# A change to a kernel

A Trainium2 kernel in raw Bass. Each change is traced through the code before it is run; then its result is given, and at the end why.

## The inputs

From the reference program:

~~~python
D_MODEL = 1024
BATCH = 1
SEQ = 512
DEPTH = 2
DEC_BATCH = 8
DEC_SEQ = 1
PAST_LEN = 2048
PAGE_SIZE = 128
N_MIXERS = 2
N_MLA_LAYERS = (DEPTH + 1) // 2
N_POOL_LAYERS = DEPTH // 2
EPS = 1e-6
N_HEADS = 8
QK_NOPE_DIM = 128
QK_ROPE_DIM = 64
V_HEAD_DIM = 128
Q_LORA_RANK = 384
KV_LORA_RANK = 256
CACHE_ROW = KV_LORA_RANK + QK_ROPE_DIM
ROPE_THETA = 10000.0
ATTN_SCALE = (QK_NOPE_DIM + QK_ROPE_DIM) ** -0.5
Q_BLOCK = 128
POOL_WINDOWS = (2, 4, 8, 16)
POOL_GROUPS = len(POOL_WINDOWS)
POOL_GROUP_DIM = D_MODEL // POOL_GROUPS
POOL_STATE_LEN = max(POOL_WINDOWS) - 1
PEER_HEADS = 8
PEER_N_KEYS = 128
PEER_N_EXPERTS = PEER_N_KEYS * PEER_N_KEYS
PEER_TOPK = 16
PEER_QUERY_DIM = 256
PEER_HALF = PEER_QUERY_DIM // 2
PEER_BLOCK = 128
PAGE_POOL_NUM = 5
PAGE_POOL_DEN = 4
kernel_name = 'hybrid_mla_pool_peer_adaln_step'
~~~

## The kernel

This version passes the check below. Parts that the changes do not touch are left out, as marked.

~~~python
from contextlib import ExitStack
import numpy as np
import concourse.bass as bass
from concourse import mybir
F32 = mybir.dt.float32
U32 = mybir.dt.uint32
I32 = mybir.dt.int32
ALU = mybir.AluOpType
ACT = mybir.ActivationFunctionType
AX_X = mybir.AxisListType.X
P = 128
D = 1024
DC = D // P
SEQ = 512
NT = SEQ // P
NS = 8
NC = NS + 1
PAST = 2048
PAGE = 128
NPG = PAST // PAGE
DEPTH = 2
EPS = 1e-6
NH = 8
NOPE, ROPE, VD = 128, 64, 128
QH = NOPE + ROPE
QL, KL = 384, 256
QLC, KLC = QL // P, KL // P
ROW = KL + ROPE
# ... lines 29 to 31 left out
GD = D // 4
STATE = 15
PH = 8
NK = 128
TOPK = 16
PEER_HALF = 128
NQ = PH * 2
KK = PH * TOPK
# ... lines 40 to 42 left out
ADA = 6 * D
def shape_constants():
    inv = (10000.0 ** (-np.arange(0, ROPE, 2) / ROPE)).astype(np.float32)
    pos = np.concatenate([np.arange(SEQ), np.full(NS, PAST)]).astype(np.float32)
# ... lines 47 to 59 left out
    band = np.zeros((P, 4, 4, P), np.float32)
# ... lines 61 to 69 left out
def decoder_step(nc, T, O):
    ctx = ExitStack()
    with ctx:
# ... lines 73 to 75 left out
        def sem(name):
            if name not in sems:
                sems[name] = ctx.enter_context(nc.semaphore(name))
            return sems[name]
        ada_rows = nc.dram_tensor("ada_rows", (DEPTH, NC, ADA), F32, kind="Internal").ap()
        W = 11904
        x_tok = sb("x_tok", [P, NT + 1, D])
        big = sb("big", [P, 16384])
        ring = sb("ring", [P, 8, D])
        mod_mix = sb("mod_mix", [P, 3, D])
        mod_smp = sb("mod_smp", [P, 3, D])
        hT = sb("hT", [P, DC * P])
        hbuf = sb("hbuf", [P, 3, D])
        work = sb("work", [P, W])
        small = sb("small", [P, 3 * P + NS + 2 * TOPK])
        tiny = sb("tiny", [P, 64])
        newton = sb("newton", [P, 48])
        ones = sb("ones", [P, P])
        ident = small[:, 0:P]
# ... lines 95 to 99 left out
        pos = [0]
        def region(base, size, total):
            o = pos[0]
            pos[0] += size
            assert pos[0] <= total, (pos[0], total)
# ... lines 105 to 112 stand in the diff
        w_out = ring[:, :, :]
        pos[0] = 0
        knT = region(work, NH * SEQ, W).rearrange("p (h n) -> p h n", h=NH)
        krT = region(work, SEQ, W)
        rows = region(work, (NT + 1) * ROW, W).rearrange("p (t n) -> p t n", t=NT + 1)
        latT = region(work, KLC * P, W).rearrange("p (c n) -> p c n", c=KLC)
# ... lines 119 to 124 left out
        ctxT = region(work, KLC * P, W)
        rot = sb("rot", [P, 2, ROPE])
        spare = mod_smp[:, :, :].rearrange("p m n -> p (m n)")
        gain_all = spare[:, 0:ZW + QH + NOPE]
        sq = spare[:, ZW + QH + NOPE:ZW + QH + NOPE + NH * QH]
        ks = hbuf[:, 1, :]
# ... lines 131 to 146 stand in the diff
        cact = hbuf[:, 2, 0:DC * NC].rearrange("p (c n) -> p c n", c=DC)
        def ada_bias(l):
            return work[0:NC, 0:ADA] if l == 0 else ring[0:NC, 0:6, :].rearrange("p a n -> p (a n)")
        q_abs = keep[:, 0:128].rearrange("p (c m) -> p c m", c=KLC)
        q_rot = keep[0:ROPE, 128:192]
        s_own = keep[0:1, 192:256]
        pages = sb("pages", [1, NS * NPG], mybir.dt.int32)
        pos[0] = 0
        mod_ffn = region(work, 3 * D, W).rearrange("p (m n) -> p m n", m=3)
        keysT = region(work, NQ * NK, W)
        shared = region(work, 5 * 2 * NK + 2 * D, W)
        q_tok, qT, sco, cand, hits = (shared[:, i * 2 * NK:(i + 1) * 2 * NK] for i in range(5))
        gain, mixed = shared[:, 10 * NK:10 * NK + D], shared[:, 10 * NK + D:10 * NK + 2 * D]
# ... lines 160 to 168 left out
        expert = [region(work, KK, W) for _ in range(2)]
        gate = [region(work, KK, W) for _ in range(2)]
        turn = region(work, 2 * GRP, W).bitcast(U32).rearrange("p (b j) -> p b j", b=2)
        dots = region(work, GRP, W)
        acts = region(work, GRP, W)
        wts = region(work, GRP, W)
        diag = region(work, GRP * P, W).rearrange("p (j n) -> p j n", j=GRP)
# ... lines 176 to 186 stand in the diff
        STEPS = KK // GRP
        SSTEPS = PH // GRP
        before = [0]
        for _, t in units:
            before.append(before[-1] + (STEPS if t < NT else SSTEPS))
        FREE = 2 * GRP
        ybank = lambda u: pb[4 + u % 2 * 2:6 + u % 2 * 2]
# ... lines 194 to 196 left out
        class Turns:
            def __init__(self, eng, own):
                self.eng, self.own, self.n, self.given = eng, own, {}, {}
            def next(self, name, unit=1, times=1):
                self.n[name] = self.n.get(name, 0) + unit * times
                self.eng.wait_ge(sem(name), self.n[name])
            def done(self, ins, name=None):
                name = name or self.own
                self.given[name] = self.given.get(name, 0) + 1
                ins.then_inc(sem(name), 1)
# ... lines 207 to 213 stand in the diff
        def _(sp):
            w = Turns(sp, "sp")
            def ld(dst, src, name):
                sp.dma_start(dst, src).then_inc(sem(name), 16)
            ld(small[:, :], T["small"], "consts_in")
            ld(hbuf[:, 0, 0:DC * NC].rearrange("p (c n) -> p c n", c=DC), T["cT"].rearrange("(c p) n -> p c n", p=P), "c_in")
            ld(pages[:, :], T["page_table"].rearrange("(a s) g -> a (s g)", a=1), "table_in")
# ... lines 221 to 226 left out
            for l in range(DEPTH):
                for j in range(ADA // 512):
                    i = l * (ADA // 512) + j
                    if i >= 4:
                        sp.wait_ge(sem("ada_ps"), i - 3)
# ... lines 232 to 237 left out
                    if i >= 2:
                        sp.wait_ge(sem("ada_row"), i - 1)
                        store_ada(i - 2)
            for i in (2 * ADA // 512 - 2, 2 * ADA // 512 - 1):
                sp.wait_ge(sem("ada_row"), i + 1)
                store_ada(i)
            for j in range(2):
                sp.wait_ge(sem(f"ada_out{j}"), 16 * (ADA // 512))
            def mods(dst, l, first, who, n, norm, gain_=hT):
                for m, k in ((0, 1), (1, 0), (2, 2)):
                    cols = slice((first + k) * D, (first + k + 1) * D)
                    src = ada_rows[l, NC - 1, cols].partition_broadcast(n) if who == "prompt" else ada_rows[l, 0:NS, cols]
                    ld(dst[0:n, m, :], src, "mods_in")
                ld(gain_[0:n, :], norm.partition_broadcast(n), "mods_in")
            sp.wait_ge(sem("ada_ps"), 2 * ADA // 512)
# ... lines 253 to 259 left out
            sp.wait_ge(sem("ada_row"), 2 * ADA // 512)
# ... lines 261 to 266 left out
            for n_, t in enumerate(mla_order):
# ... lines 268 to 274 left out
                else:
                    ld(O["rows_s"].rearrange("l b s n -> (l b s) n"), rows[0:NS, NT, :], "rows_out")
                    w.next("own_ready")
                    ld(own_dram, tiny[0:NS, 40:48], "own_out")
            w.next("qk_norm")
            for t in range(NT):
                w.next("x_mixed")
            sp.wait_ge(sem("rows_out"), 16 * (NT + 1))
            sp.wait_ge(sem("own_out"), 16)
            ld(s_own, own_dram.rearrange("(a s) h -> a (s h)", a=1), "own_in")
# ... lines 285 to 324 stand in the diff
                        ld(O["y_p"][0, (t - 1) * P:t * P, :], x_tok[:, t - 1, :], "y_out")
            w.next("x_routed")
            ld(O["y_s"].rearrange("b s d -> (b s) d"), x_tok[0:NS, NT, :], "y_out")
            sp.wait_ge(sem("y_out"), 16 * (NT + 1))
        @block.tensor
        def _(pe):
            w = Turns(pe, "pe")
            mm = pe.matmul
# ... lines 333 to 349 left out
            for i, t in enumerate(mla_order):
# ... lines 351 to 378 left out
                if t < NT:
# ... lines 380 to 416 left out
                    last.then_inc(sem("mix_ps"), 1)
                else:
                    for h in range(NH):
                        pe.transpose(pb[6][:, h * NS:(h + 1) * NS], q3[:, h, 0:NOPE], ident[0:n, 0:n])
                        last = pe.transpose(pb[7][0:ROPE, h * NS:(h + 1) * NS], q3[:, h, NOPE:QH], ident[0:n, 0:n])
                    last.then_inc(sem("qkT_ps"), 1)
                    w.next("qkT_ready")
                    for c in range(KLC):
                        for h in range(NH):
                            last = mm(pb[2][:, (c * NH + h) * NS:(c * NH + h + 1) * NS], w_ukT[:, h, c * P:(c + 1) * P],
                                      qnT[:, h * NS:(h + 1) * NS], start=True, stop=True)
# ... lines 428 to 471 stand in the diff
                    last = mm(pb[0][:, h * NS:(h + 1) * NS], w_uv[:, c, h * VD:(h + 1) * VD], ctx_s[:, c, h, :],
                              start=(c == 0), stop=(c == KLC - 1))
            last.then_inc(sem("o_ps"), 1)
            w.next("o_ready")
            for b in range(2):
                for h in range(NH):
                    last = mm(pb[6 + b][0:NS, :], oT_s[:, h * NS:(h + 1) * NS], w_out[:, h, b * 512:(b + 1) * 512],
                              start=(h == 0), stop=(h == NH - 1))
            last.then_inc(sem("mix_ps"), 1)
            def pool(t):
# ... lines 482 to 508 stand in the diff
                t = units[v][1]
                n = tokens(t)
                w.next("h_ready")
                for c in range(DC):
                    k = c if n == NS else c % 4
                    last = pe.transpose(pb[3 if c // 4 or n == NS else 0][:, k * n:k * n + n], hbuf[0:n, v % 3, c * P:(c + 1) * P],
                                        ident[0:n, 0:n])
                last.then_inc(sem("peer_hT_ps"), 1)
            def queries(v, h, first=False):
                n = tokens(units[v][1])
# ... lines 519 to 525 stand in the diff
                              start=(c == 0), stop=(c == DC - 1))
                last.then_inc(sem("q_ps"), 1)
            def queries_T(v, h):
                n = tokens(units[v][1])
                pe.wait_ge(sem("q_ready"), first_head(v, h) + 1)
                if n == NS:
                    pe.sem_inc(sem("wait_done"), 1)
# ... lines 533 to 542 left out
            def expert_turn(u, k):
                n = tokens(units[u][1])
                for j in range(GRP):
                    pe.wait_ge(sem("diag_set"), k * GRP + (before[u] * GRP + GRP + j + 1))
                    pe.wait_ge(sem(f"v_in{j}"), k * 16 + (before[u] + 1) * 16)
                    for half in range(2):
                        last = mm(ybank(u)[half][0:n, :], diag[:, j, 0:n], ring[:, GRP + j, half * 512:(half + 1) * 512],
                                  start=False, stop=False, skip_group_check=True)
                    last.then_inc(sem("v_used"), 1)
            def open_y(u):
                n = tokens(units[u][1])
# ... lines 554 to 564 stand in the diff
                    for k in range(4):
                        if u is not None:
                            expert_turn(u, h * 4 + k)
                        if not last:
                            (lambda: queries(v, h + 1), lambda: queries_T(v, h + 1), lambda: key_scores(v, h + 1), lambda: None)[k]()
                        elif nxt is not None:
# ... lines 571 to 575 left out
                head(PH - 1, True)
                if u is not None:
                    close_y(u)
                if nxt is not None:
                    key_scores(nxt, 0)
            pe.sem_inc(sem("v_used"), FREE)
# ... lines 582 to 589 stand in the diff
                    key_scores(u, 0)
                    route(u, None, u + 1)
                if t < NT:
                    route(u + 1, u, u + 2 if t + 2 <= NT else None)
                else:
                    w.next("route_done")
                    for half in range(2):
# ... lines 597 to 605 left out
        def _(act):
            w = Turns(act, "act_step")
            def copy(out, in_, name=None):
                w.done(act.activation(out, in_, ACT.Copy), name)
# ... lines 610 to 618 left out
            for t in mla_order:
# ... lines 620 to 654 left out
                for h in range(NH):
# ... lines 656 to 658 left out
                    copy(pT[:, 0:keys], pb[2][:, 0:keys], "pT_ready")
                    w.next("cT_ps")
                    copy(ctxT[:, :], pb[3][:, 0:256], "cT_ready")
                w.next("o_ps")
# ... lines 663 to 685 stand in the diff
                n = tokens(units[v][1])
                w.next("peer_hT_ps")
                if n == P:
                    copy(hT[:, 0:512], pb[0][:, :])
                    copy(hT[:, 512:1024], pb[3][:, :], "peer_hT_ready")
                else:
                    copy(hT[:, 0:DC * NS], pb[3][:, 0:DC * NS], "peer_hT_ready")
            def copy_queries(v, h):
                n = tokens(units[v][1])
                act.wait_ge(sem("q_ps"), first_head(v, h) + 1)
                act.activation(q_tok[0:n, :], pb[0][0:n, 0:2 * NK], ACT.Copy).then_inc(sem("q_ready"), 1)
# ... lines 697 to 700 left out
            def copy_scores(v, h):
# ... lines 702 to 704 left out
                act.activation(sco[0:n, :], pb[2][0:n, 0:2 * NK], ACT.Copy).then_inc(sem("sco_ready"), 1)
# ... lines 706 to 719 left out
            def route(v, u, nxt):
# ... lines 721 to 730 left out
                with act.Fori(0, PH - 1) as h:
                    head(h, False)
                head(PH - 1, True)
                if nxt is not None:
                    copy_scores(nxt, 0)
            for u, (l, t) in enumerate(units):
                if t == 0:
# ... lines 738 to 748 stand in the diff
                    copy_scores(u, 0)
                    route(u, None, u + 1)
                if t < NT:
                    route(u + 1, u, u + 2 if t + 2 <= NT else None)
                else:
                    w.next("lane_ps")
                    for half in range(2):
# ... lines 756 to 759 left out
        def _(pool):
            nc.gpsimd.memset(ones[:, :], 1.0).then_inc(sem("ones_set"), 1)
            for u, (l, t) in enumerate(units):
                pool.wait_ge(sem("expert_set"), u + 1)
                if u == 0:
                    pool.wait_ge(sem("mix_ps"), NT + 1)
                with pool.Fori(0, (before[u + 1] - before[u]) // 2) as r:
                    for half in range(2):
                        base = before[u] + half
                        pool.wait_ge(sem("u_used"), r * 2 * GRP + (base * GRP + GRP))
                        pool.sem_inc(sem("slot_turn"), 1)
                        pool.wait_ge(sem("v_used"), r * 2 * GRP + (base * GRP + GRP))
                        pool.sem_inc(sem("slot_turn"), 1)
                        src = expert[u % 2].bitcast(U32) if t < NT else e_lane
                        pool.tensor_copy(turn[:, half, :], src[:, bass.ds(r * 2 * GRP + half * GRP, GRP)]).then_inc(sem("turn_set"), 1)
                        pool.wait_ge(sem("turn_set"), r * 2 + (base + 1))
                        pool.sem_inc(sem("slot_turn"), 1)
                        for kind, table, used in (("u", T["peer_u"].rearrange("l e d -> (l e) d"), "u_used"),
                                                  ("v", T["peer_v"].rearrange("l e d -> (l e) d"), "v_used")):
                            for j in range(GRP):
                                pool.wait_ge(sem(used), r * 2 * GRP + (base * GRP + GRP + j + 1))
                                pool.sem_inc(sem("slot_turn"), 1)
# ... lines 782 to 785 left out
        def _(dve):
            w = Turns(dve, "dve_step")
            d = w.done
            tt, ts, stt = dve.tensor_tensor, dve.tensor_scalar, dve.scalar_tensor_tensor
# ... lines 790 to 794 left out
            for i in range(2 * ADA // 512):
# ... lines 796 to 800 left out
                d(tt(mod_mix[0:NC, 0, i % 2 * 512:(i % 2 + 1) * 512], pb[i % 2][0:NC, :], bias[:, j * 512:(j + 1) * 512], ALU.add), "ada_row")
            def inverse_root(y, v, t, link):
                link(ts(y.bitcast(I32), v.bitcast(I32), -0.5, float(0x5F3759DF), ALU.mult, ALU.add))
                for _ in range(3):
                    link(tt(t, y, y, ALU.mult))
                    link(stt(t, t, -0.5, v, ALU.mult, ALU.mult))
# ... lines 807 to 813 stand in the diff
                inverse_root(tiny[0:n, 2:3], tiny[0:n, 1:2], newton[0:n, 0:1], d)
                d(stt(hb[0:n, :], xt[0:n, :], tiny[0:n, 2:3], m[0:n, 0, :], ALU.mult, ALU.mult))
                d(tt(hb[0:n, :], hb[0:n, :], m[0:n, 1, :], ALU.add), "h_ready")
            def add_mixed(t, gate_, name="x_mixed", banks=None, tmp=hT):
                n = tokens(t)
                for b, bank in enumerate(banks or pb[6:8]):
                    part = slice(b * 512, (b + 1) * 512)
                    d(tt(tmp[0:n, part], bank[0:n, :], gate_[0:n, part], ALU.mult))
                    d(tt(x_tok[0:n, t, part], x_tok[0:n, t, part], tmp[0:n, part], ALU.add), name if b else None)
# ... lines 823 to 828 left out
            def rotate(out1, out2, m1, m2):
                half = ROPE // 2
                d(tt(out1, m1[..., 0:half], m2[..., half:ROPE], ALU.subtract))
                return tt(out2, m2[..., 0:half], m1[..., half:ROPE], ALU.add)
            for i, t in enumerate(mla_order):
# ... lines 834 to 892 left out
                for h in range(NH):
                    if h + 1 < NH:
                        row_max(h + 1)
                    w.next("p_ready")
                    d(dve.reciprocal(tiny[:, 61:62], tiny[:, 58 + h % 2:59 + h % 2]))
                    d(ts(probs[:, h % 2, 0:keys], probs[:, h % 2, 0:keys], tiny[:, 61:62], None, ALU.mult), "p_norm")
# ... lines 899 to 910 stand in the diff
                        ins.then_inc(sem("smp_step"), 1)
                        dve.wait_ge(sem("smp_step"), r * LINKS + at[0])
# ... lines 913 to 943 stand in the diff
            LINKS_HEAD = 26
            def rank(v, h, last, nxt):
                l, t = units[v]
                n = tokens(t)
                G = first_head(v, h)
                at = [0]
                def e(ins, name=None):
                    if name is None:
                        at[0] += 1
                        ins.then_inc(sem("head_step"), 1)
                        dve.wait_ge(sem("head_step"), G * LINKS_HEAD + at[0])
                    else:
                        ins.then_inc(sem(name), 1)
                        dve.wait_ge(sem(name), G + (2 if name == "sides_done" else 1))
                def link(ins):
                    e(ins)
                    dve.sem_inc(sem("link_done"), 1)
                def topk(src, rest, v8, i8):
                    dve.sem_inc(sem("link_done"), 1)
# ... lines 963 to 1000 left out
            def expert_turn(u, k):
                t = units[u][1]
                hb = hbuf[:, u % 3, :] if t < NT else hbuf[:, (u + 1) % 3, :]
# ... lines 1004 to 1011 left out
                dve.sem_inc(sem("dots_set"), 1)
                dve.wait_ge(sem("acts_set"), k + (before[u] + 2))
                dve.wait_ge(sem("diag_set"), k * GRP + (before[u] * GRP + GRP))
                tt(wts[:, :], acts[:, :], g_all[:, bass.ds(k * GRP, GRP)], ALU.mult).then_inc(sem("wts_set"), 1)
            def route(v, u, nxt):
# ... lines 1017 to 1024 left out
                if units[v][1] < NT:
                    dve.sem_inc(sem("expert_set"), 1)
                else:
                    dve.sem_inc(sem("route_done"), 1)
            dve.sem_inc(sem("u_used"), FREE)
            dve.sem_inc(sem("acts_set"), 1)
            dve.sem_inc(sem("diag_set"), GRP)
            dve.sem_inc(sem("sides_done"), 1)
# ... lines 1033 to 1055 stand in the diff
                else:
                    w.next("lane_ps")
                    pick = lane_pick[:, :].rearrange("p (a h k) -> p a h k", a=2, h=PH)
                    d(tt(pick, pb[2][:, 0:2 * KK].rearrange("p (a h k) -> p a h k", a=2, h=PH), lane.unsqueeze(1).unsqueeze(1).to_broadcast([P, 2, PH, TOPK]), ALU.mult))
                    d(dve.tensor_reduce(g_lane[:, :], pick[:, 1], AX_X, ALU.add))
                    d(dve.tensor_reduce(e_pick[:, :], pick[:, 0], AX_X, ALU.add))
                    d(ts(e_lane[:, :], e_pick[:, :], 1.0, None, ALU.mult), "expert_set")
# ... lines 1063 to 1072 left out
def kernel(**inputs):
# ... lines 1074 to 1082 left out
    arrays, T, O = {}, {}, {}
    for name, a in host.items():
        arrays["in_" + name] = a
        T[name] = nc.dram_tensor("in_" + name, a.shape, mybir.dt.from_np(a.dtype), kind="ExternalInput").ap()
    for name, shape in _OUTS:
        O[name] = nc.dram_tensor("out_" + name, shape, F32, kind="ExternalOutput").ap()
# ... lines 1089 to 1091 left out
~~~

## The check

Each version is built for the chip and then run in the instruction-level simulator with its race detector on. The run must end, and the outputs must be finite and agree with the reference within bounds. A version can fail by a data race, a semaphore race, a deadlock, NaN or inf, wrong values, a read of memory that it has not written, or a refusal by the build. The simulator fills memory that was never written with NaN and refuses most reads of bytes that still belong to an earlier tile.

## Change 1, to the kernel above

~~~diff
--- before.py
+++ after.py
@@ -105,8 +105,10 @@
             return base[:, o:o + size]
         w_in = region(big, DC * ZW, 16384).rearrange("p (c n) -> p c n", c=DC)
         w_uq = region(big, QLC * NH * QH, 16384).rearrange("p (c n) -> p c n", c=QLC)
+        w_uk_at = pos[0]
         w_uk = region(big, KLC * NH * NOPE, 16384).rearrange("p (c n) -> p c n", c=KLC)
         w_uv = region(big, KLC * NH * VD, 16384).rearrange("p (c n) -> p c n", c=KLC)
+        w_ukT_at = pos[0]
         w_ukT = region(big, NH * KL, 16384).rearrange("p (h n) -> p h n", h=NH)
         w_q = big[:, :].rearrange("p (c n) -> p c n", c=DC)
         w_ada = big[:, :].rearrange("p (s c n) -> p s c n", s=4, c=DC)
@@ -131,16 +133,19 @@
         oT = hbuf[:, 2, :]
         probs = hT[:, :].rearrange("p (b n) -> p b n", b=2)
         pos[0] = 0
-        cached = region(work, (NPG + 1) * ROW, W).rearrange("p (g n) -> p g n", g=NPG + 1)
-        cachedT = region(work, 2 * 3 * P, W).rearrange("p (b n) -> p b n", b=2)
-        ksq = region(work, 2 * D, W).rearrange("p (b n) -> p b n", b=2)
-        kss = region(work, NPG * NH, W)
-        krn = region(work, NPG * NH, W)
-        krt = region(work, NPG * NH, W)
-        sc_s = region(work, (NPG + 1) * NH, W).rearrange("p (g h) -> p g h", g=NPG + 1)
-        ps_s = region(work, (NPG + 1) * NH, W).rearrange("p (g h) -> p g h", g=NPG + 1)
-        ctx_s = region(work, KLC * NH * NS, W).rearrange("p (c h s) -> p c h s", c=KLC, h=NH)
-        oT_s = region(work, NH * NS, W)
+        cached = region(work, 2 * (NPG + 1) * ROW, W).rearrange("p (b g n) -> p b g n", b=2, g=NPG + 1)
+        after_mix = mod_mix[:, :, :].rearrange("p m n -> p (m n)")
+        pos[0] = 0
+        cachedT = region(after_mix, 2 * 3 * P, 3 * D).rearrange("p (b n) -> p b n", b=2)
+        kss = region(after_mix, NPG * NH, 3 * D)
+        krn = region(after_mix, NPG * NH, 3 * D)
+        krt = region(after_mix, NPG * NH, 3 * D)
+        sc_s = region(after_mix, (NPG + 1) * NH, 3 * D).rearrange("p (g h) -> p g h", g=NPG + 1)
+        ps_s = region(after_mix, (NPG + 1) * NH, 3 * D).rearrange("p (g h) -> p g h", g=NPG + 1)
+        ctx_s = region(after_mix, KLC * NH * NS, 3 * D).rearrange("p (c h s) -> p c h s", c=KLC, h=NH)
+        oT_s = region(after_mix, NH * NS, 3 * D)
+        ksq = hbuf[:, 0:2, :]
+        PGRP = 4
         keep = sb("keep", [P, 256])
         own_dram = nc.dram_tensor("own_scores", (NS, NH), F32, kind="Internal").ap()
         zero = causal
@@ -176,11 +181,11 @@
         e_lane = region(work, PH, W).bitcast(U32)
         g_lane = region(work, PH, W)
         e_pick = region(work, PH, W)
-        lane_pick = region(work, 2 * KK, W)
-        band, dT = shared[:, 0:16 * P], shared[:, 16 * P:16 * P + D]
-        state = mod_smp[:, 0, :]
-        pool_gain = mod_smp[:, 1, :]
-        w_pool = big[:, 0:DC * GD].rearrange("p (c n) -> p c n", c=DC)
+        lane_pick = cand
+        w_pool = region(work, DC * GD, W).rearrange("p (c n) -> p c n", c=DC)
+        dT = [shared[:, 0:D], mixed]
+        band = ring[:, 0:2, :].rearrange("p a n -> p (a n)")
+        pool_gain, state = ring[:, 2, :], ring[:, 3, :]
         pb = [ctx.enter_context(nc.psum_tensor(f"bank{i}", [P, 512], F32)) for i in range(8)]
         units = [(l, t) for l in range(DEPTH) for t in range(NT + 1)]
         tokens = lambda t: P if t < NT else NS
@@ -207,7 +212,7 @@
                 self.eng.wait_ge(sem(name), self.given[name])
         for name in ("x_in", "consts_in", "c_in", "b_in", "table_in", "mix_w_in", "out_w_in", "gains_in", "rot_in",
                      "mods_in", "keys_in", "query_w_in", "pool_in", "state_in", "rows_out", "own_out", "own_in",
-                     "y_out", "state_out", "dve_step", "act_step", "idx_read", "slot_turn"):
+                     "y_out", "state_out", "dve_step", "act_step", "idx_read", "slot_turn", "pool_w_in", "smp_mods_in", "link_done", "wait_done", "head_step", "smp_step"):
             sem(name)
         block = ctx.enter_context(nc.Block())
         @block.sync
@@ -285,40 +290,57 @@
             w.next("smp_clear")
             ld(mod_smp[0:NS, 2, :], ada_rows[0, 0:NS, 2 * D:3 * D], "mods_in")
             w.next("table_in", 16)
-            sp.sem_inc(sem("cached_free"), 1)
-            with sp.Fori(0, NS) as r:
-                sp.wait_ge(sem("cached_free"), r + 1)
+            def load_pages(r, b):
                 for g in range(NPG):
                     page = sp.value_load(pages[0:1, bass.ds(r * NPG + g, 1)], min_val=0, max_val=T["cache_mla"].shape[1] - 1)
-                    ld(cached[:, g, :], T["cache_mla"][0, bass.ds(page, 1)].rearrange("a p n -> (a p) n"), f"page_in{g}")
-                ld(cached[0:1, NPG, 0:KL], O["rows_s"][0, bass.ds(r, 1), 0, 0:KL], f"page_in{NPG}")
+                    ld(cached[:, b, g, :], T["cache_mla"][0, bass.ds(page, 1)].rearrange("a p n -> (a p) n"), f"page_in{g // PGRP}_{b}")
+                ld(cached[0:1, b, NPG, 0:KL], O["rows_s"][0, bass.ds(r, 1), 0, 0:KL], f"page_in{NPG // PGRP}_{b}")
+            def query_weights(l, chunks):
+                for c in chunks:
+                    ld(w_q[:, c, :], T["w_peer_q"][l, c * P:(c + 1) * P, :], "query_w_in")
+            load_pages(0, 0)
+            load_pages(1, 1)
+            free_chunks = [c for c in range(DC) if (c + 1) * PH * 2 * NK <= w_uk_at or c * PH * 2 * NK >= w_ukT_at]
+            query_weights(0, free_chunks)
+            with sp.Fori(0, NS // 2 - 1) as r:
+                for b in range(2):
+                    sp.wait_ge(sem("ctx_ps"), r * 2 + (b + 1))
+                    load_pages(r * 2 + (2 + b), b)
             w.next("x_mixed")
             for l in range(DEPTH):
                 if l:
+                    w.next("mods_set")
+                    w.next("route_done")
+                    ld(keysT, T["subkeysT"][l], "keys_in")
+                    query_weights(l, range(DC))
                     w.next("x_routed")
-                    ld(w_pool, T["w_pool"][0].rearrange("g (a p) n -> p (g a) n", p=P), "pool_in")
+                    ld(pool_gain, T["pool_scale"][0].partition_broadcast(P), "pool_in")
                     ld(band.rearrange("p (k n) -> p k n", k=16), T["band"].rearrange("p (k n) -> p k n", k=16), "pool_in")
-                    mods(mod_mix, 1, 0, "prompt", P, T["norm_mix"][1])
-                    ld(pool_gain, T["pool_scale"][0].partition_broadcast(P), "pool_in")
-                    w.next("mods_set")
+                    for m, k in ((0, 1), (1, 0), (2, 2)):
+                        ld(mod_smp[0:NS, m, :], ada_rows[l, 0:NS, k * D:(k + 1) * D], "smp_mods_in")
+                    ld(state[0:NS * STATE], T["state_pool"].rearrange("l b r d -> (l b r) d"), "state_in")
+                    ld(O["pst_s"][0, :, 0:STATE - 1, :], T["state_pool"][0, :, 1:STATE, :], "state_out")
+                    w.next("smp_mods_set")
+                    mods(mod_ffn, l, 3, "prompt", P, T["norm_ffn"][l], gain)
                     for t in range(NT):
                         w.next("x_mixed")
-                    ld(O["pst_p"][0, 0], hbuf[P - STATE:P, (NT - 1) % 2, :], "state_out")
-                    mods(mod_mix, 1, 0, "sample", NS, T["norm_mix"][1])
-                    w.next("mods_set")
-                    ld(state[0:NS * STATE], T["state_pool"].rearrange("l b r d -> (l b r) d"), "state_in")
-                    ld(O["pst_s"][0, :, 0:STATE - 1, :], T["state_pool"][0, :, 1:STATE, :], "state_out")
+                    ld(O["pst_p"][0, 0], hbuf[P - STATE:P, (NT - 1) % 3, :], "state_out")
                     w.next("x_mixed")
-                    ld(O["pst_s"][0, :, STATE - 1, :], hbuf[0:NS, NT % 2, :], "state_out")
-                ld(w_q, T["w_peer_q"][l].rearrange("(c p) n -> p c n", p=P), "query_w_in")
-                ld(keysT, T["subkeysT"][l], "keys_in")
-                mods(mod_ffn, l, 3, "prompt", P, T["norm_ffn"][l], gain)
+                    ld(O["pst_s"][0, :, STATE - 1, :], hbuf[0:NS, NT % 3, :], "state_out")
+                else:
+                    mods(mod_ffn, l, 3, "prompt", P, T["norm_ffn"][l], gain)
+                    ld(keysT, T["subkeysT"][l], "keys_in")
+                    query_weights(l, [c for c in range(DC) if c not in free_chunks])
                 for m, k in ((0, 1), (1, 0), (2, 2)):
                     ld(mod_smp[0:NS, m, :], ada_rows[l, 0:NS, (3 + k) * D:(4 + k) * D], "smp_mods_in")
                 w.next("mods_set")
                 if l:
                     sp.wait_ge(sem("state_out"), 48)
                     sp.sem_inc(sem("hbuf_free"), 1)
+                else:
+                    w.next("smp_mods_set")
+                    ld(w_pool, T["w_pool"][0].rearrange("g (a p) n -> p (g a) n", p=P), "pool_w_in")
+                    mods(mod_mix, 1, 0, "prompt", P, T["norm_mix"][1], gain)
                 for t in range(1, NT + 1):
                     w.next("x_routed")
                     if l:
@@ -428,44 +450,59 @@
                     last.then_inc(sem("qa_ps"), 1)
             w.next("smp_clear")
             w.next("ones_set")
-            with pe.Fori(0, NS) as r:
-                def turn_page(g):
-                    pe.wait_ge(sem(f"page_in{g}"), r * 16 + 16)
-                    for c in range(KLC):
-                        pe.transpose(pb[6 + g % 2][:, c * P:(c + 1) * P], cached[:, g, c * P:(c + 1) * P], ident)
-                    pe.transpose(pb[6 + g % 2][0:ROPE, 2 * P:3 * P], cached[:, g, KL:ROW], ident).then_inc(sem("page_ps"), 1)
-                turn_page(0)
+            def turn_page(r, b, g):
+                if g % PGRP == 0:
+                    pe.wait_ge(sem(f"page_in{g // PGRP}_{b}"), (r - b) * (16 * PGRP // 2) + 16 * PGRP)
+                for c in range(KLC):
+                    pe.transpose(pb[6 + g % 2][:, c * P:(c + 1) * P], cached[:, b, g, c * P:(c + 1) * P], ident)
+                pe.transpose(pb[6 + g % 2][0:ROPE, 2 * P:3 * P], cached[:, b, g, KL:ROW], ident).then_inc(sem("page_ps"), 1)
+            def spread_max(r, b):
+                pe.wait_ge(sem("s_max"), r + 1)
+                pe.transpose(pb[5][0:NH, 0:P], tiny[:, 0:NH], ident).then_inc(sem("max_ps"), 1)
+            def spread_max2(r, b):
+                pe.wait_ge(sem("max_diag"), r + 1)
+                mm(pb[5][:, P:P + NH], ones[0:NH, :], tiny[0:NH, 16:16 + NH], start=True, stop=True).then_inc(sem("maxb_ps"), 1)
+            def context(r, b):
+                pe.wait_ge(sem("p_sum"), r + 1)
+                mm(pb[5][:, 144:144 + NH], ones[:, :], tiny[:, 24:24 + NH], start=True, stop=True)
+                pe.wait_ge(sem(f"page_in{NPG // PGRP}_{b}"), (r - b) * 8 + 16)
+                for c in range(KLC):
+                    for g in range(NPG + 1):
+                        last = mm(pb[5][:, 160 + c * NH:160 + (c + 1) * NH], cached[:, b, g, c * P:(c + 1) * P], ps_s[:, g, :],
+                                  start=(g == 0), stop=(g == NPG))
+                last.then_inc(sem("ctx_ps"), 1)
+            def sequence(r, b, last_one):
                 for g in range(NPG):
                     if g + 1 < NPG:
-                        turn_page(g + 1)
-                    pe.wait_ge(sem("pageT"), r * NPG + g + 1)
-                    b = g % 2
+                        turn_page(r, b, g + 1)
+                    elif not last_one:
+                        turn_page(r + 1, 1 - b, 0)
+                    pe.wait_ge(sem("pageT"), r * NPG + (g + 1))
+                    h = g % 2
+                    at = b * 256 + g * 16
                     for c in range(KLC):
-                        mm(pb[4][:, g * 16:g * 16 + 8], cachedT[:, b, c * P:(c + 1) * P], q_abs[:, c, bass.ds(r * NH, NH)],
+                        mm(pb[4][:, at:at + 8], cachedT[:, h, c * P:(c + 1) * P], q_abs[:, c, bass.ds(r * NH, NH)],
                            start=(c == 0), stop=(c == KLC - 1), skip_group_check=True)
-                    mm(pb[4][:, g * 16 + 8:g * 16 + 16], cachedT[0:ROPE, b, 2 * P:3 * P], q_rot[:, bass.ds(r * NH, NH)],
+                    mm(pb[4][:, at + 8:at + 16], cachedT[0:ROPE, h, 2 * P:3 * P], q_rot[:, bass.ds(r * NH, NH)],
                        start=True, stop=True, skip_group_check=True)
-                    if g >= 2:
-                        pe.wait_ge(sem("k_squares"), r * NPG + g - 1)
+                    if not (isinstance(r, int) and r == 0 and g < 2):
+                        pe.wait_ge(sem("k_squares"), r * NPG + (g - 1))
                     for half in range(2):
                         for c in range(KLC):
-                            last = mm(pb[2 * b + half][:, :], cachedT[:, b, c * P:(c + 1) * P], w_uk[:, c, half * 512:(half + 1) * 512],
+                            last = mm(pb[2 * h + half][:, :], cachedT[:, h, c * P:(c + 1) * P], w_uk[:, c, half * 512:(half + 1) * 512],
                                       start=(c == 0), stop=(c == KLC - 1))
                     last.then_inc(sem("kk_ps"), 1)
-                pe.wait_ge(sem("s_max"), r + 1)
-                pe.transpose(pb[5][0:NH, 0:P], tiny[:, 0:NH], ident).then_inc(sem("max_ps"), 1)
-                pe.wait_ge(sem("max_diag"), r + 1)
-                mm(pb[5][:, P:P + NH], ones[0:NH, :], tiny[0:NH, 16:16 + NH], start=True, stop=True).then_inc(sem("maxb_ps"), 1)
-                pe.wait_ge(sem("p_sum"), r + 1)
-                mm(pb[5][:, 144:144 + NH], ones[:, :], tiny[:, 24:24 + NH], start=True, stop=True)
-                pe.wait_ge(sem(f"page_in{NPG}"), r * 16 + 16)
-                for c in range(KLC):
-                    for g in range(NPG + 1):
-                        last = mm(pb[5][:, 160 + c * NH:160 + (c + 1) * NH], cached[:, g, c * P:(c + 1) * P], ps_s[:, g, :],
-                                  start=(g == 0), stop=(g == NPG))
-                last.then_inc(sem("ctx_ps"), 1)
-                pe.wait_ge(sem("ctx_ps"), r + 1)
-                pe.sem_inc(sem("cached_free"), 1)
+                    if g in tail_steps and not (isinstance(r, int) and r == 0):
+                        tail_steps[g](r - 1, 1 - b)
+            tail_steps = {3: spread_max, 5: spread_max2, 9: context}
+            turn_page(0, 0, 0)
+            sequence(0, 0, False)
+            with pe.Fori(0, NS // 2 - 1) as i:
+                sequence(i * 2 + 1, 1, False)
+                sequence(i * 2 + 2, 0, False)
+            sequence(NS - 1, 1, True)
+            for step in tail_steps.values():
+                step(NS - 1, 1)
             pe.wait_ge(sem("ctx_ready"), NS)
             for h in range(NH):
                 for c in range(KLC):
@@ -482,27 +519,30 @@
                 n = tokens(t)
                 w.next("h_ready")
                 if t == 0:
-                    w.next("pool_in", 16, 3)
+                    w.next("pool_w_in", 16)
+                    w.next("pool_in", 16, 2)
                 if t == NT:
                     w.next("state_in", 16)
-                hb = hbuf[:, t % 2, :]
+                hb = hbuf[:, t % 3, :]
                 bd = band.rearrange("p (k g n) -> p k g n", k=4, g=4)
                 for c in range(DC):
-                    out = pb[c // 4 if n == P else 0][:, (c % 4 if n == P else c) * n:(c % 4 if n == P else c) * n + n]
+                    out = pb[t % 2 * 2 + (c // 4 if n == P else 0)][:, (c % 4 if n == P else c) * n:(c % 4 if n == P else c) * n + n]
                     ch = slice(c * P, (c + 1) * P)
                     if t == NT:
                         mm(out, state[0:NS * STATE, ch], bd[0:NS * STATE, 3, c // 2, 0:NS], start=True, stop=False)
                         last = mm(out, hb[0:NS, ch], bd[0:NS, 3, c // 2, NS:2 * NS], start=False, stop=True)
                     else:
                         if t:
-                            mm(out, hbuf[:, (t - 1) % 2, ch], bd[:, 2, c // 2, :], start=True, stop=False)
+                            mm(out, hbuf[:, (t - 1) % 3, ch], bd[:, 2, c // 2, :], start=True, stop=False)
                         last = mm(out, hb[:, ch], bd[:, min(t, 1), c // 2, :], start=(t == 0), stop=True)
                 last.then_inc(sem("dT_ps"), 1)
+            def pool_map(t):
+                n = tokens(t)
                 w.next("dT_ready")
                 for g in range(4):
                     for a in range(2):
                         c = 2 * g + a
-                        last = mm(pb[6 + g // 2][0:n, g % 2 * GD:(g % 2 + 1) * GD], dT[:, c * n:(c + 1) * n], w_pool[:, c, :],
+                        last = mm(pb[4 + t % 2 * 2 + g // 2][0:n, g % 2 * GD:(g % 2 + 1) * GD], dT[t % 2][:, c * n:(c + 1) * n], w_pool[:, c, :],
                                   start=(a == 0), stop=(a == 1))
                 last.then_inc(sem("mix_ps"), 1)
             def hidden_T(v):
@@ -519,7 +559,7 @@
                 if first:
                     w.next("peer_hT_ready")
                     if units[v][1] == 0:
-                        w.next("query_w_in", 16)
+                        w.next("query_w_in", 16, DC)
                         w.next("keys_in", 16)
                 for c in range(DC):
                     last = mm(pb[0][0:n, 0:2 * NK], hT[:, c * n:(c + 1) * n], w_q[:, c, bass.ds(h * 2 * NK, 2 * NK)],
@@ -554,11 +594,11 @@
                 if u >= 2:
                     pe.wait_ge(sem("x_routed"), u - 1)
                 for half in range(2):
-                    mm(ybank(u)[half][0:n, :], zero[:, 0:n], w_q[:, 0, half * 512:(half + 1) * 512],
-                       start=True, stop=False, skip_group_check=True)
+                    for k in range(4):
+                        mm(ybank(u)[half][0:n, k * P:(k + 1) * P], zero[:, 0:n], ident, start=True, stop=False, skip_group_check=True)
             def close_y(u):
                 n = tokens(units[u][1])
-                mm(ybank(u)[1][0:n, 0:64], zero[:, 0:n], w_q[:, 0, 0:64], start=False, stop=True, skip_group_check=True)\
+                mm(ybank(u)[1][0:n, 0:64], zero[:, 0:n], ident[:, 0:64], start=False, stop=True, skip_group_check=True)\
                     .then_inc(sem("y_ps"), 1)
             def route(v, u, nxt):
                 def head(h, last):
@@ -582,8 +622,11 @@
             for u, (l, t) in enumerate(units):
                 if t == 0:
                     if l:
+                        pool(0)
                         for k in range(NT + 1):
-                            pool(k)
+                            if k < NT:
+                                pool(k + 1)
+                            pool_map(k)
                     hidden_T(u)
                     queries(u, 0, True)
                     queries_T(u, 0)
@@ -663,23 +706,30 @@
                 copy(oT[:, 0:512], pb[4][:, :])
                 copy(oT[:, 512:1024], pb[5][:, :], "o_ready")
             w.next("smp_clear")
-            with act.Fori(0, NS) as r:
+            def square(r, k):
+                act.wait_ge(sem("kk_ps"), r * NPG + (k + 1))
+                if not (isinstance(r, int) and r == 0 and k < 2):
+                    act.wait_ge(sem("k_sums"), r * NPG + (k - 1))
+                for half in range(2):
+                    last = act.activation(ksq[:, k % 2, half * 512:(half + 1) * 512], pb[2 * (k % 2) + half][:, :], ACT.Square)
+                last.then_inc(sem("k_squares"), 1)
+            def exp_scores(r):
+                act.wait_ge(sem("s_shift"), r + 1)
+                act.activation(ps_s[:, :, :], sc_s[:, :, :], ACT.Exp).then_inc(sem("ps_ready"), 1)
+            def sequence(r):
                 for g in range(NPG):
-                    def square(k):
-                        act.wait_ge(sem("kk_ps"), r * NPG + k + 1)
-                        if k >= 2:
-                            act.wait_ge(sem("k_sums"), r * NPG + k - 1)
-                        for half in range(2):
-                            last = act.activation(ksq[:, k % 2, half * 512:(half + 1) * 512], pb[2 * (k % 2) + half][:, :], ACT.Square)
-                        last.then_inc(sem("k_squares"), 1)
-                    act.wait_ge(sem("page_ps"), r * NPG + g + 1)
+                    act.wait_ge(sem("page_ps"), r * NPG + (g + 1))
                     act.activation(cachedT[:, g % 2, 0:256], pb[6 + g % 2][:, 0:256], ACT.Copy)
                     act.activation(cachedT[0:ROPE, g % 2, 256:384], pb[6 + g % 2][0:ROPE, 256:384], ACT.Copy).then_inc(sem("pageT"), 1)
                     if g:
-                        square(g - 1)
-                square(NPG - 1)
-                act.wait_ge(sem("s_shift"), r + 1)
-                act.activation(ps_s[:, :, :], sc_s[:, :, :], ACT.Exp).then_inc(sem("ps_ready"), 1)
+                        square(r, g - 1)
+                    if g == 7 and not (isinstance(r, int) and r == 0):
+                        exp_scores(r - 1)
+                square(r, NPG - 1)
+            sequence(0)
+            with act.Fori(1, NS) as r:
+                sequence(r)
+            exp_scores(NS - 1)
             w.next("o_ps")
             copy(oT_s[:, :], pb[0][:, 0:64], "o_ready")
             def copy_hidden_T(v):
@@ -738,11 +788,13 @@
                     if l:
                         for k in range(NT + 1):
                             w.next("dT_ps")
+                            if k >= 2:
+                                act.wait_ge(sem("mix_ps"), NT + k)
                             if k < NT:
-                                copy(dT[:, 0:512], pb[0][:, :])
-                                copy(dT[:, 512:1024], pb[1][:, :], "dT_ready")
+                                copy(dT[k % 2][:, 0:512], pb[k % 2 * 2][:, :])
+                                copy(dT[k % 2][:, 512:1024], pb[k % 2 * 2 + 1][:, :], "dT_ready")
                             else:
-                                copy(dT[:, 0:DC * NS], pb[0][:, 0:DC * NS], "dT_ready")
+                                copy(dT[k % 2][:, 0:DC * NS], pb[k % 2 * 2][:, 0:DC * NS], "dT_ready")
                     copy_hidden_T(u)
                     copy_queries(u, 0)
                     copy_queries_T(u, 0)
@@ -807,7 +859,7 @@
                     link(stt(y, t, 1.5, y, ALU.add, ALU.mult))
             def set_mods(m, n, gain_=hT, loads=("mods_in", 16, 4)):
                 w.next(*loads)
-                d(stt(m[0:n, 0, :], m[0:n, 0, :], 1.0, gain_[0:n, :], ALU.add, ALU.mult), "mods_set" if loads[0] == "mods_in" else None)
+                d(stt(m[0:n, 0, :], m[0:n, 0, :], 1.0, gain_[0:n, :], ALU.add, ALU.mult), "mods_set" if loads[0] == "mods_in" else "smp_mods_set")
             def norm(xt, hb, m, n):
                 d(stt(hb[0:n, :], xt[0:n, :], 1.0, xt[0:n, :], ALU.mult, ALU.mult, accum_out=tiny[0:n, 0:1]))
                 d(ts(tiny[0:n, 1:2], tiny[0:n, 0:1], 1.0 / D, EPS, ALU.mult, ALU.add))
@@ -899,12 +951,13 @@
                 w.next("mix_ps")
                 add_mixed(t, mod_mix[:, 2, :])
             d(dve.memset(sc_s[:, :, :], LOWEST))
-            d(dve.memset(cached[:, NPG, :], 0.0), "smp_clear")
+            for b in range(2):
+                d(dve.memset(cached[:, b, NPG, :], 0.0), "smp_clear" if b else None)
             w.next("own_in", 16)
             d(dve.memset(zero, 0.0), "zero_set")
-            LINKS = 16
-            with dve.Fori(0, NS) as r:
-                at = [0]
+            LINKS = 14
+            def chain(r, start):
+                at = [start]
                 def e(ins, name=None):
                     if name is None:
                         at[0] += 1
@@ -913,31 +966,54 @@
                     else:
                         ins.then_inc(sem(name), 1)
                         dve.wait_ge(sem(name), r + 1)
-                for g in range(NPG):
-                    dve.wait_ge(sem("k_squares"), r * NPG + g + 1)
-                    dve.tensor_reduce(kss[:, g * NH:(g + 1) * NH], ksq[:, g % 2, :].rearrange("p (h d) -> p h d", h=NH), AX_X, ALU.add)\
-                        .then_inc(sem("k_sums"), 1)
+                return e, at
+            def final_scores(r, b):
                 dve.wait_ge(sem("k_sums"), r * NPG + NPG)
+                e, at = chain(r, 0)
                 e(ts(kss[:, :], kss[:, :], 1.0 / NOPE, EPS, ALU.mult, ALU.add))
                 inverse_root(krn[:, :], kss[:, :], krt[:, :], e)
                 dve.wait_ge(sem("kk_ps"), r * NPG + NPG)
-                both = pb[4][:, 0:256].rearrange("p (g a h) -> p g a h", g=NPG, a=2)
+                both = pb[4][:, b * 256:(b + 1) * 256].rearrange("p (g a h) -> p g a h", g=NPG, a=2)
                 e(tt(sc_s[:, 0:NPG, :], both[:, :, 0, :], krn[:, :].rearrange("p (g h) -> p g h", g=NPG), ALU.mult))
                 e(tt(sc_s[:, 0:NPG, :], sc_s[:, 0:NPG, :], both[:, :, 1, :], ALU.add))
                 e(ts(sc_s[0:1, NPG, :], s_own[:, bass.ds(r * NH, NH)], 1.0, None, ALU.mult))
                 e(dve.tensor_reduce(tiny[:, 0:NH], sc_s[:, :, :].rearrange("p g h -> p h g"), AX_X, ALU.max), "s_max")
+                assert at[0] == LINKS
+            def top(r):
                 dve.wait_ge(sem("max_ps"), r + 1)
-                e(dve.tensor_reduce(tiny[0:NH, 8:9], pb[5][0:NH, 0:P], AX_X, ALU.max))
-                e(ts(tiny[0:NH, 16:24], ident[0:NH, 0:NH], tiny[0:NH, 8:9], None, ALU.mult), "max_diag")
+                dve.tensor_reduce(tiny[0:NH, 8:9], pb[5][0:NH, 0:P], AX_X, ALU.max).then_inc(sem("smp_tail"), 1)
+                dve.wait_ge(sem("smp_tail"), r * 2 + 1)
+                ts(tiny[0:NH, 16:24], ident[0:NH, 0:NH], tiny[0:NH, 8:9], None, ALU.mult).then_inc(sem("max_diag"), 1)
+            def shift(r):
                 dve.wait_ge(sem("maxb_ps"), r + 1)
-                e(tt(sc_s[:, :, :], sc_s[:, :, :], pb[5][:, P:P + NH].unsqueeze(1).to_broadcast([P, NPG + 1, NH]), ALU.subtract), "s_shift")
+                tt(sc_s[:, :, :], sc_s[:, :, :], pb[5][:, P:P + NH].unsqueeze(1).to_broadcast([P, NPG + 1, NH]), ALU.subtract)\
+                    .then_inc(sem("s_shift"), 1)
+            def sums(r):
                 dve.wait_ge(sem("ps_ready"), r + 1)
-                e(dve.tensor_reduce(tiny[:, 24:24 + NH], ps_s[:, :, :].rearrange("p g h -> p h g"), AX_X, ALU.add), "p_sum")
+                dve.tensor_reduce(tiny[:, 24:24 + NH], ps_s[:, :, :].rearrange("p g h -> p h g"), AX_X, ALU.add).then_inc(sem("p_sum"), 1)
+            def contexts(r):
                 dve.wait_ge(sem("ctx_ps"), r + 1)
-                e(dve.reciprocal(tiny[:, 32:40], pb[5][:, 144:144 + NH]))
-                e(tt(ctx_s[:, :, :, bass.ds(r, 1)].rearrange("p c h s -> p c (h s)"), pb[5][:, 160:160 + 2 * NH].rearrange("p (c h) -> p c h", c=KLC),
-                     tiny[:, 32:40].unsqueeze(1).to_broadcast([P, KLC, NH]), ALU.mult), "ctx_ready")
-                assert at[0] == LINKS
+                dve.reciprocal(tiny[:, 32:40], pb[5][:, 144:144 + NH]).then_inc(sem("smp_tail"), 1)
+                dve.wait_ge(sem("smp_tail"), r * 2 + 2)
+                tt(ctx_s[:, :, :, bass.ds(r, 1)].rearrange("p c h s -> p c (h s)"), pb[5][:, 160:160 + 2 * NH].rearrange("p (c h) -> p c h", c=KLC),
+                   tiny[:, 32:40].unsqueeze(1).to_broadcast([P, KLC, NH]), ALU.mult).then_inc(sem("ctx_ready"), 1)
+            tail_steps = {4: top, 6: shift, 8: sums, 14: contexts}
+            def sequence(r, b):
+                for g in range(NPG):
+                    dve.wait_ge(sem("k_squares"), r * NPG + (g + 1))
+                    dve.tensor_reduce(kss[:, g * NH:(g + 1) * NH], ksq[:, g % 2, :].rearrange("p (h d) -> p h d", h=NH), AX_X, ALU.add)\
+                        .then_inc(sem("k_sums"), 1)
+                    if g in tail_steps and not (isinstance(r, int) and r == 0):
+                        tail_steps[g](r - 1)
+                final_scores(r, b)
+            sequence(0, 0)
+            with dve.Fori(0, NS // 2 - 1) as i:
+                sequence(i * 2 + 1, 1)
+                sequence(i * 2 + 2, 0)
+            sequence(NS - 1, 1)
+            for step in tail_steps.values():
+                step(NS - 1)
+            dve.wait_ge(sem("ctx_ready"), NS)
             w.next("mods_in", 16)
             w.next("mix_ps")
             add_mixed(NT, mod_smp[:, 2, :])
@@ -1033,23 +1109,23 @@
             for u, (l, t) in enumerate(units):
                 if t == 0:
                     if l:
-                        w.next("pool_in", 16, 3)
-                        set_mods(mod_mix, P)
+                        w.next("pool_in", 16, 2)
                         d(tt(mod_mix[:, 2, :], mod_mix[:, 2, :], pool_gain, ALU.mult))
-                        for k in range(NT):
-                            norm(x_tok[:, k, :], hbuf[:, k % 2, :], mod_mix, P)
+                        norm(x_tok[:, 0, :], hbuf[:, 0, :], mod_mix, P)
+                        set_mods(mod_smp, NS, gain, ("smp_mods_in", 16, 3))
+                        d(tt(mod_smp[0:NS, 2, :], mod_smp[0:NS, 2, :], pool_gain[0:NS], ALU.mult))
+                        for k in range(NT + 1):
+                            if k < NT:
+                                norm(x_tok[:, k + 1, :], hbuf[:, (k + 1) % 3, :], mod_mix if k + 1 < NT else mod_smp, tokens(k + 1))
                             w.next("mix_ps")
-                            add_mixed(k, mod_mix[:, 2, :])
-                        set_mods(mod_mix, NS)
-                        d(tt(mod_mix[0:NS, 2, :], mod_mix[0:NS, 2, :], pool_gain[0:NS], ALU.mult))
-                        norm(x_tok[:, NT, :], hbuf[:, NT % 2, :], mod_mix, NS)
-                        w.next("mix_ps")
-                        add_mixed(NT, mod_mix[:, 2, :])
+                            add_mixed(k, (mod_mix if k < NT else mod_smp)[:, 2, :], "x_mixed", pb[4 + k % 2 * 2:6 + k % 2 * 2])
                     set_mods(mod_ffn, P, gain)
                     if l:
                         w.next("hbuf_free")
                     norm(x_tok[:, t, :], hbuf[:, u % 3, :], mod_ffn, P)
                     set_mods(mod_smp, NS, gain, ("smp_mods_in", 16, 3))
+                    if not l:
+                        set_mods(mod_mix, P, gain)
                     route(u, None, u + 1)
                 if t < NT:
                     route(u + 1, u, u + 2 if t + 2 <= NT else None)
~~~

### Trace

1. Hunks in order.
- Layout: `cached` becomes two buffers in `work`. The sample scratch moves into `mod_mix`, and `ksq` into `hbuf[:, 0:2]`.
- Peer layout: `lane_pick` becomes `cand`, `w_pool` a region of `work`, `dT` two halves, and `band`, `pool_gain` and `state` ring slots 0 to 3.
- SP: pages prefetch two sequences ahead, `w_q` loads in chunks, and the layer-1 loads are reordered.
- PE: the sample loop becomes a pipeline. Bank 4 is split by `at = b * 256 + g * 16`, and tails of sequence r-1 run inside r. `pool` is split from `pool_map`, and `open_y` uses `ident`.
- ACT: `square` and `exp_scores` are pipelined, and `dT` alternates.
- DVE: `final_scores` and four tails, `LINKS = 14`, and a pipelined pool loop.

2. Space. `cached` takes 2*17*320 = 10880 of 11904. The scratch in `mod_mix` is 768 + 3*128 + 2*136 + 128 + 64 = 1616 of 3072. The peer regions of `work` are partly left out (lines 160 to 168), so that total cannot be formed, and the assertion in `region` stays open.

3. Does an early `w_q` chunk overwrite live weights? The starts give 8*704 + 3*1536 = 10240 for `w_uk_at`, and 14336 for `w_ukT_at`. A chunk is 2048, so chunks 0 to 4 and 7 are free, while 5 and 6 cover `w_uk` and `w_uv`. Those two load after the sample's `x_mixed`, when both are finished with. The eight increments match `w.next("query_w_in", 16, DC)`.

4. Page counts. Each group holds four loads, worth 64. For r=0, b=0 the PE wait is 64; for r=1, b=1 it is (0)*32+64 = 64; for r=2 it is 128; for r=7, b=1 it is 6*32+64 = 256, the fourth use of that buffer. The own row gives 16, 16, 32 and, at r=7, 64. SP refills buffer b at `ctx_ps` r*2+(b+1), after the last read of it. These counts agree.

5. Can the pipeline stall? In sequence r+1, PE waits `s_max` of r at g=3. DVE reaches it from `k_sums` of r, page 15, whose inputs PE has already issued. At g=5 PE waits `max_diag`; DVE runs `top` after page 4, whose square ACT does after copying page 5, already transposed at PE step 4. At g=9 `p_sum` needs `sums` at page 8, and `exp_scores` at ACT step 7 follows `shift` at DVE step 6. Every producer precedes its waiter, and the refill of r+1 (freed at g=9 of r) precedes `turn_page(r + 1, 1 - b, 0)` at g=15. No cycle appears.

6. Step counts: one `ts`, ten links of `inverse_root`, two `tt` and one `ts` make 14, equal to `LINKS`. `smp_tail` goes 2r+1, then 2r+2.

7. Scratch reuse. `sc_s` is rewritten by `final_scores(r+1)` after `sums(r)` saw `ps_ready`. `ps_s` is rewritten after `s_shift` of r+1, which follows `contexts(r)` and so `ctx_ps`. Bank 5 goes to r+1 only after `s_max` of r+1, which follows `contexts(r)` on DVE. Banks 6 and 7 and `cachedT` keep the two-page distance across sequences.

8. Does the split of bank 4 keep PE and DVE apart? DVE in `final_scores(r, b)` reads `both = pb[4][:, b * 256:(b + 1) * 256]`, after `k_sums` and `kk_ps` reach r*16+16. PE meanwhile starts sequence r+1 and writes `pb[4][:, at:at + 8]` in the other half. Take r=0: DVE reads columns 0 to 255, PE writes from 256. The bytes are disjoint, but the bank and the quadrants are the same.

9. What could order them? At g=0 of r=1 PE waits only `pageT` 17 before writing bank 4. The later `k_squares` waits are 15 and 16 at g=0 and g=1, and 17 at g=2, and none passes through `final_scores`. `pageT` 18 and 19 come from ACT after `square(1, 0)`, which waits only `k_sums` 15. For g=3, `pageT` 20 follows `square(1, 1)`, which waits `k_sums` 16, incremented just before `final_scores(0, 0)` starts. The first wait on `s_max` is `spread_max`, after the g=3 writes. So the writes of pages 0 to 3 are unordered with both DVE reads of bank 4.

10. Could they coincide in time? DVE runs eleven links before its two reads. ACT in that window does the two-half `square(1, 1)` and then the copy for page 3, after which PE writes bank 4. These are spans of similar length, and no semaphore closes the overlap. The Trainium skill's PSUM page states that two engines in one bank and quadrant collide even at disjoint columns, and says to guard PSUM by bank and quadrant, not by address. The old loop had PE wait `s_max` and then `ctx_ps` before its next sequence, which ordered these accesses; that order is gone. The pattern repeats for r = 0 to 6.

11. Remaining places. Four `start=True` matmuls in `open_y` clear one another's bits in a bank, but all data is zero, so the first later write overwrites and then accumulates, which is harmless by the PSUM page's rule. In the pool loop, `norm(3)` rewrites `hbuf` slot 0 after `mix_ps` of map 1, behind `pool(1)`. `pool_map(2)` writes banks 4 and 5 behind `h_ready` of tile 3, after `add_mixed(0)`. ACT's `NT + k` is exactly the count after map k-2.

12. Loads of layer 1. `gain` holds `norm_mix[1]` until `smp_mods_set`, then `norm_ffn[1]`. `mods_in` batches of four are consumed in issue order. `state_out` totals 48. Ring slots 0 to 3 are loaded after the fifth `x_routed` and gathered into only after `expert_set` of unit 5. `pool_in` is two loads and both readers wait for two. Whether left-out expert lines scribble on `gain` is not printed.

13. Weighing: the counts, buffers and pipeline order close everywhere that is printed. The one open place is bank 4, where PE writes for sequence r+1 and DVE reads for sequence r have no ordering wait. It is met first at the boundary between sequences 0 and 1. The values themselves would be right byte by byte, so the forecast is a PSUM bank conflict rather than wrong numbers. The doubt is whether the detector sees disjoint columns of a bank as a conflict.

Verdict before the run: it fails with a data race (chance of passing: 42 in 100).

### Result

The version failed with a data race.

~~~text
PsumBankConflict: PSUM bank conflict (core 0): DVE READ(bank4) and the earlier PE WRITE(bank4) both use PSUM bank 4, partitions 0-31, and nothing orders them: the earlier instruction is PE instruction #1145 and engine DVE is only synchronized with PE instructions through #1130.
Prior Instruction I-2806 :  PE Matmult out=[dt.float32@bank4_set+272:[[512, 128], [1, 8]]] in=[dt.float32@keep_set:R[PE_tmp_2782][[256, 128], [1, 8]], dt.float32@mod_mix_set+512:[[3072, 128], [1, 128]]] start_tensor_calc=False stop_tensor_calc=True tile_size=(128, 128) tile_position=(0, 0) 
Current Instruction I-11588 : DVE TensorTensor wait:S[kk_ps]>=16 out=[dt.float32@mod_mix_set+1152:[[3072, 128], [1, 128]]] in=[dt.float32@bank4_set:[[512, 128], [16, 16], [1, 8]], dt.float32@mod_mix_set+896:[[3072, 128], [1, 128]]] op=AluOpType.mult  update:S[smp_step]++1
~~~

## Trying a fix

Steps 8 and 9 found it. Offset 272 is `at` for b=1, g=1, the score matmul of page 1 in sequence 1; the DVE multiply with `kk_ps` >= 16 is `final_scores(0, 0)`. PE needs `s_max` of the previous sequence before its first bank 4 write.

~~~diff
--- before.py
+++ after.py
@@ -481,4 +481,6 @@
                     h = g % 2
                     at = b * 256 + g * 16
+                    if g == 0 and not (isinstance(r, int) and r == 0):
+                        pe.wait_ge(sem("s_max"), r)
                     for c in range(KLC):
                         mm(pb[4][:, at:at + 8], cachedT[:, h, c * P:(c + 1) * P], q_abs[:, c, bass.ds(r * NH, NH)],
~~~

`s_max` reaches r only after both DVE reads of bank 4 for sequence r-1, so every score matmul of sequence r follows them. No cycle appears: those reads need only the squares and matmuls of sequence r-1, all issued before the wait, and `context(r - 2)` ran at page 9. The later tails keep their counts. The remaining risk is a second fault, hidden so far, in the rewritten pool loop or in the layer-1 loads, some of it resting on left-out lines. Chance of passing: 77 in 100.

The patched version passed the check.

The run confirms that waiting for `s_max` before page 0 orders DVE's reads ahead of the next sequence's score writes, and that no deadlock or second fault follows; the patched version was not run on a chip. It cures the fault. It gives up the overlap of the score and key matmuls of pages 0 to 3 with the previous sequence's `final_scores`; the transposes of pages 0 and 1 still run ahead of the wait.

## Why change 1 failed

PSUM has to be guarded by bank and quadrant: disjoint columns of one bank do not separate two engines. The message applies that rule, and the Trainium skill's PSUM page agrees. Before the change, PE waited on `s_max` within the same trip, and DVE raises it only after both reads. If the accesses overlap on a chip (not run), `PSUM_COLLISION` follows, with wrong read data.

The trace in hindsight. The forecast was right. Steps 8 and 9 decided it: they found the shared bank and the missing wait, and the message names one of their pages 0 to 3.

One detail in step 9 is false: "`pageT` 18 and 19 come from ACT after `square(1, 0)`". ACT copies page 1 (`pageT` 18) before `square(r, g - 1)` with g=1, so only 19 follows it. The conclusion stands.

The doubt in step 13, whether disjoint columns of a bank count as a conflict, is settled: they do. The `work` total, open in step 2, fits, since the patched version builds and passes with the same layout. Step 12's open question about the left-out expert lines brought no failure either. Step 3's 704 for `ZW` is not printed.

To carry over. When a loop is pipelined so that PE starts the next trip while DVE still reads the last one's PSUM results, check that the two trips use different banks, or different quadrants of one bank, or are ordered by a wait. Different columns of one bank and quadrant do not separate them.
